# A change to a kernel

A Trainium2 kernel in raw Bass. Each change is traced through the code before it is run; then its result is given, and at the end why.

## The inputs

From the reference program:

~~~python
D_MODEL = 1024
BATCH = 1
SEQ = 512
DEPTH = 2
GRID_W = 64
CTX_LEN = 256
BRANCH = 256
MIX_WIDTH = 4 * BRANCH
CONV_K = 3
ATT_HEADS = 4
ATT_KV_HEADS = 2
HEAD_DIM = 64
ROPE_THETA = 10000.0
Q_BLOCK = 128
HG_HEADS = 4
HG_DK = BRANCH // HG_HEADS
HG_DV = BRANCH // HG_HEADS
HG_CHUNK = 64
FN_GROUPS = 4
FN_DIM = BRANCH // FN_GROUPS
EPS = 1e-6
IN_SPLITS = (256, 256, 256, 256,
             256, 128, 128, 256,
             256, 256, 256, 256, 256,
             256, 256)
IN_COLS = 3584
DEPTH_2 = 1
MEM_LEN = 256
ATTN_HEADS = 8
ATTN_KV_HEADS = 2
ATTN_HEAD_DIM = 64
ATTN_GROUP = ATTN_HEADS // ATTN_KV_HEADS
WINDOW = 128
ATTN_BLOCK = 128
DN_HEADS = 4
DN_HEAD_K = 128
DN_HEAD_V = 128
DN_CONV = 5
DN_CHUNK = 64
N_DIRS = 2
CROSS_HEADS = 4
CROSS_HEAD_DIM = D_MODEL // CROSS_HEADS
D_FF = -(-8 * D_MODEL // (3 * 256)) * 256
ATTN_WIDTH = ATTN_HEADS * ATTN_HEAD_DIM
DN_WIDTH = DN_HEADS * DN_HEAD_V
MIX_WIDTH_2 = ATTN_WIDTH + DN_WIDTH
_drawn_inputs = setup_inputs
def setup_inputs(seed=0):
    out = dict(first_inputs(seed))
    for name, value in second_inputs(seed + 1).items():
        if name != "x":
            out[name + "_2"] = value
    return out
def setup_inputs(seed=0):
    import zlib
    import numpy as np
    out = dict(_drawn_inputs(seed))
    spreads = {}
    factors = {'ctx': 6.41,
     'q_norm_g': 8.0,
     'k_norm_g': 8.0,
     'hgrn_lb': 4.22,
     'hgrn_norm_g': 2.711,
     'g_dn_out_2': 4.08,
     'attn_sink_2': 41.129,
     'g_mix_post_2': 3.407,
     'g_cross_pre_2': 4.478,
     'g_mem_2': 2.889,
     'g_cross_post_2': 12.92,
     'g_ffn_pre_2': 10.842,
     'g_ffn_post_2': 22.671}
    for name, (base, spread) in spreads.items():
        noise = np.random.default_rng([zlib.crc32(name.encode()), seed]).standard_normal(out[name].shape)
        drawn = base * np.exp(spread * noise) if base else spread * noise
        out[name] = __import__('jax').numpy.asarray(drawn.astype(out[name].dtype))
    for name, factor in factors.items():
        out[name] = (out[name] * factor).astype(out[name].dtype)
    return out
~~~

## The kernel

This version passes the check below. Parts that the changes do not touch are left out, as marked.

~~~python
from contextlib import ExitStack
import numpy as np
import concourse.bass as bass
from concourse import mybir
F32 = mybir.dt.float32
F32R = mybir.dt.float32r
I32 = mybir.dt.int32
ALU = mybir.AluOpType
ACT = mybir.ActivationFunctionType
AX = mybir.AxisListType
P = 128
D = 1024
# ... lines 13 to 15 left out
CH = 128
NCH, NLAT = TOK // CH, LAT // CH
EPS = 1e-6
DEPTH = 2
HD = 64
RING = 5
CHUNK = KT * P
HG_LEVELS = 6
# ... lines 24 to 31 left out
N_MOD = 3 * KT
MOD_FIRST = 2 * KT
N_GATE = N_MOD - MOD_FIRST
FOURIER_CHUNKS = {0: NLAT // 2 + 1, 1: NLAT // 2}
def chunk_plan():
    at, plan = 0, {}
# ... lines 38 to 63 left out
    at, out = 0, {}
# ... lines 65 to 68 left out
CONST_COLS, N_CONST = table([("ident", P), ("ones", P), ("pick", 2), ("pad", 62), ("ones_head", P), ("rot_pair", P), ("cos", LAT), ("sin", LAT),
# ... lines 70 to 80 left out
    at, plan = 0, {}
# ... lines 82 to 92 left out
def build(nc, tokens, mem, positions, weights, const_d, const2_d, par_d, out):
    with ExitStack() as ctx:
        def sb(name, shape, dt=F32):
            return ctx.enter_context(nc.sbuf_tensor(name, shape, dt))
        def sem(name):
            return ctx.enter_context(nc.semaphore(name))
# ... lines 99 to 118 left out
        wide_ps = ctx.enter_context(nc.psum_tensor("wide_ps", [P, 2, 1024], F32))
        pair_ps = ctx.enter_context(nc.psum_tensor("pair_ps", [P, 1024], F32))
        duo_ps = ctx.enter_context(nc.psum_tensor("duo_ps", [P, 1024], F32))
        xn_t = xn[:, :].rearrange("p (k t) -> p k t", k=KT)
        cst = {n: const[:, a:b] for n, (a, b) in CONST_COLS.items()}
# ... lines 124 to 127 left out
        row_max, neg_max, row_sum, row_inv = (small[:, 168 + 8 * n:176 + 8 * n] for n in range(4))
# ... lines 129 to 171 left out
        at_s, at_max, at_exp, at_p, at_pt_ps, at_pt, at_o_ps, at_out = (
            sem(n) for n in ("at_s", "at_max", "at_exp", "at_p", "at_pt_ps", "at_pt", "at_o_ps", "at_out"))
# ... lines 174 to 197 left out
        def keys_of(c):
            return (0, TOK) if c < NLAT else (LAT, TOK)
        ATT0 = {0: 0, 1: len(att_pairs(0))}
        ATT_TURNS = [3 if c < NLAT else 1 for ly in range(DEPTH) for _, c in att_pairs(ly)]
        TURN0 = [sum(ATT_TURNS[0:p]) for p in range(len(ATT_TURNS) + 1)]
        level_count = lambda ly, j, l, d: ((2 * ly + j) * HG_LEVELS + l) * 2 + d + 1
        qk_square, qk_root, qk_turned = root, qe_2[:, :], state_flat
        SILU_TILES = list(HQ) + [t + j for t in (HZ, AZ, FZ, CZ) for j in range(2)]
        def qk_tiles(ly):
            return [(AQ, width(ly, AQ)), (AQ + 1, width(ly, AQ)), (AK, TOK)]
        def hg_order(d):
# ... lines 209 to 214 stand in the diff
        ft_buf = xn[:, 2 * TOK:2 * TOK + 12 * 2 * P].rearrange("p (t f) -> p t f", f=2 * P)
        def ft_groups(ly):
            return [(s, j, 2 * g) for s in (0, 1)[:2 - ly] for j in range(2) for g in range((NLAT, 2)[s] // 2)]
        ft_units = lambda ly: [(s, j) for s in (0, 1)[:2 - ly] for j in range(2)]
        FT_GROUP0 = {0: 0, 1: len(ft_groups(0))}
        ft_group_count = lambda s, j: (2, 4, 5, 6)[2 * s + j]
        ft_bank = lambda s, j: (duo_ps, pair_ps)[s][:, 512 * j:512 * j + 512]
        ft_group_bank = lambda g: (pair_ps[:, :], wide_ps[:, 1, :])[g % 4 // 2][:, 512 * (g % 2):512 * (g % 2) + 512]
# ... lines 223 to 226 left out
        mod_ps = [duo_ps[:, 512 + 2 * N_MOD * ly:512 + 2 * N_MOD * (ly + 1)] for ly in range(DEPTH)]
        def mod_row_ps(ly, b):
            if ly == 0 and b < 4:
                return wide_ps[:, b % 2, 0:2 * P]
            if ly == 0 and b < KT:
                return pair_ps[:, 512 * (b % 2):512 * (b % 2) + 2 * P]
            return duo_ps[:, 768:1024]
        first_mod_ps = lambda b: duo_ps[:, 512 * (1 - b % 2):512 * (1 - b % 2) + 2 * MOD_FIRST]
# ... lines 235 to 262 left out
        tile_2 = place(22 * LAT).rearrange("p (n t) -> p n t", t=LAT)
# ... lines 264 to 310 left out
        row_max2, neg_max2, row_sum2, row_inv2, sink_e = (small[:, 212 + 4 * n:216 + 4 * n] for n in range(5))
# ... lines 312 to 359 left out
        WIN = [(i, c) for i in range(4) for c in range(NLAT)]
        win_bank = lambda n, r: wide_ps[:, n % 2, 512 * r:512 * r + 512]
        win_turned = pair_ps[:, :].rearrange("p (r t) -> p r t", r=2)
        win_stat = lambda v, n: v[:, 2 * (n % 2):2 * (n % 2) + 2]
        CROSS = [(hd, c) for hd in range(4) for c in range(NLAT)]
        def window_keys(c):
            a, b = max(c - 1, 0), min(c + 2, NLAT)
            return a * P, b * P, (a - c + 1) * P, (b - c + 1) * P
# ... lines 368 to 374 left out
        w_s, w_max, w_exp, w_p, w_pt_ps, w_pt, w_o_ps, w_out_s = (
            sem(n) for n in ("w_s", "w_max", "w_exp", "w_p", "w_pt_ps", "w_pt", "w_o_ps", "w_out"))
# ... lines 377 to 395 left out
        def _(sp):
# ... lines 397 to 412 left out
            with sp.Fori(0, turns) as turn:
                for s in range(RING):
                    sp.wait_ge(chunk_used, turn * RING + (lead - RING + s + 1))
                    sp.dma_start(ring[:, s, :], weights[turn * RING + (lead + s)]).then_inc(landed[s], 16)
# ... lines 417 to 425 left out
        def _(pool):
            def link(ins):
                pool_count[0] += 1
                ins.then_inc(pool_chain, 1)
                pool.wait_ge(pool_chain, pool_count[0])
# ... lines 431 to 449 left out
            def split_mix(ly):
# ... lines 451 to 456 left out
                pool.wait_ge(at_out, ATT0[ly] + len(att_pairs(ly)) // 2)
# ... lines 458 to 506 left out
            for n, c in enumerate(DN_CHUNKS):
                for d in range(2):
                    qk = dn_qk(dn_unit(d, chunk_at(d, c)))
                    pool.tensor_tensor(qk, qk, cst2[f"tri{d}"].unsqueeze(1).broadcast_to([P, 4, CH]), ALU.mult).then_inc(dn_qk_ready, 1)
# ... lines 511 to 520 left out
            pool.wait_ge(w_out_s, len(WIN))
# ... lines 522 to 535 left out
        def _(act):
            act_count = [0]
            def link(ins):
                act_count[0] += 1
                ins.then_inc(act_chain, 1)
                act.wait_ge(act_chain, act_count[0])
# ... lines 542 to 549 left out
            def inverse_root(dst, src, scale, done):
                logs_and_exps()
                link(act.activation(dst, src, ACT.Ln, bias=eps[:, 0:1], scale=scale))
                act.activation(dst, dst, ACT.Exp, scale=-0.5).then_inc(done, 1)
# ... lines 554 to 577 left out
            def evacuate(stage, tile, chunks, w, dst, func=ACT.Copy, rows=P, bank=None, at=0):
# ... lines 579 to 583 left out
                act.activation(dst, wide_ps[0:rows, g % 2 if bank is None else bank, at:at + w], func).then_inc(evacuated, 1)
# ... lines 585 to 606 left out
            def modulate(ly):
                for k in range(KT):
                    act.wait_ge(mod_ready, (2 * (k + 1), 2 * KT + 2)[ly])
                    act.wait_ge(scaled, 8 * ly + k + 1)
                    for s, (a, b) in enumerate(pieces(TOK)):
                        act.activation(xn_t[:, k, a:b], xn_t[:, k, a:b], ACT.Identity, bias=mod[:, ly, k, s:s + 1],
                                       scale=mod_scale[:, ly, k, s:s + 1]).then_inc(xn_ready, 1)
# ... lines 614 to 618 left out
            def lower_bounds():
                act.wait_ge(lb_ready, 1)
                act.activation(lb, lb_e, other(ACT.Sigmoid)).then_inc(lb_ready, 1)
                act.activation(lb_rest, lb_e, other(ACT.Sigmoid), scale=-1.0).then_inc(lb_ready, 1)
            def gates(ly, j, d):
                f, k, one = hg_f(d), hg_k(j, d), slice(2 * d + j, 2 * d + j + 1)
                ins = act.activation(f, k, other(ACT.Sigmoid))
                if ly == 0:
                    act.activation(k, k, ACT.Sigmoid, scale=-1.0).then_inc(hg_gate, 1)
# ... lines 628 to 631 left out
                act.activation(k, k, ACT.Copy, scale=lb_rest[:, one]).then_inc(hg_gate, 1)
# ... lines 633 to 660 left out
            def values_by_token(ly, j):
# ... lines 662 to 664 left out
                act.activation(hg_v, duo_ps[:, 0:TOK].rearrange("p (c f) -> p c f", c=NCH), ACT.Copy).then_inc(vt_ready, 1)
# ... lines 666 to 695 left out
            def attention_exps(ly, n):
                p, (a, b) = ATT0[ly] + n, keys_of(att_pairs(ly)[n][1])
                for r in range(2):
                    m = 2 * p + r
                    act.wait_ge(at_max, m + 1)
                    act.activation(pair_probs(p)[:, r * (b - a):(r + 1) * (b - a)], wide_ps[:, r, a:b], ACT.Exp,
                                   bias=neg_max[:, m % 4:m % 4 + 1], scale=HD ** -0.5,
                                   accum_out=row_sum[:, m % 4:m % 4 + 1]).then_inc(at_exp, 1)
            def attention(ly):
                act.wait_ge(vt_ps, 3 * ly + 3)
                act.activation(v_tok, pair_ps[:, 0:TOK].rearrange("p (c f) -> p c f", c=NCH), ACT.Copy).then_inc(vt_ready, 1)
# ... lines 707 to 723 stand in the diff
                if p >= 2:
                    act.wait_ge(at_o_ps, p - 1)
                act.activation(pair_probs_t(p)[:, 512 * q:512 * q + 512], turn_bank(g), ACT.Copy).then_inc(at_pt, 1)
            def fourier_copy(ly, g):
                act.wait_ge(ft_a_ps, FT_GROUP0[ly] + g + 1)
# ... lines 729 to 733 left out
            def output(ly):
                act.wait_ge(mod_ready, 2 * KT + 3)
                for n in range(KT):
# ... lines 737 to 753 left out
                    for s, (a, b) in enumerate(pieces(w)):
                        ins = act.activation(resid[:, n % 2, a:b], wide_ps[:, g % 2, a:b], ACT.Copy,
                                             scale=mod[:, ly, 2 * KT + n, s:s + 1])
# ... lines 757 to 860 left out
            def first_gate_steps():
                act.wait_ge(gate_step, G_SUM)
                logs_and_exps()
                act.activation(beta, ab[:, :, 8:16], ACT.Exp, scale=-1.0).then_inc(gate_step, 1)
                link(act.activation(g_soft, g_tok, ACT.Abs))
                link(act.activation(g_soft, g_soft, ACT.Exp, scale=-1.0))
                act.activation(g_soft, g_soft, ACT.Ln, bias=1.0).then_inc(gate_step, 1)
                act.activation(a_exp, prm["a_log"], ACT.Exp).then_inc(gate_step, 1)
            weight_leads("proj_2", 1)
            evacuate("ab_2", 0, PLAN["ab_2"] + 1, LAT, ab_rows, rows=32)
            for t in range(22):
# ... lines 872 to 875 left out
                if t == CUM_TILE + 1:
                    act.wait_ge(gate_step, G_CUM)
                    logs_and_exps()
                    act.activation(g_exp, g_neg, ACT.Exp, scale=-1.0).then_inc(gate_step, 1)
# ... lines 880 to 882 left out
                if 0 <= q < 12:
                    act.wait_ge(cv_sum, q + 1)
                    act.activation(tile_2[:, DQ2 + q, :], conv_y[q % 2], other(ACT.Silu)).then_inc(cv_ready, 1)
                n = t - DQ2 - 3
                if 0 <= n < 8:
# ... lines 888 to 890 left out
                    act.activation(l2_square[:, n % 2, :], tile_2[:, DQ2 + n, :], ACT.Square).then_inc(l2_sq, 1)
# ... lines 892 to 898 left out
            act.activation(v_tok[:, 0:NLAT, :], duo_ps[:, 0:LAT].rearrange("p (c f) -> p c f", c=NLAT), ACT.Copy).then_inc(v2_ready, 1)
            def window_transposed(n):
                a, b, _, _ = window_keys(WIN[n][1])
                act.wait_ge(w_pt_ps, n + 1)
                if n >= 2:
                    act.wait_ge(w_o_ps, n - 1)
                act.activation(probs_t(n)[:, 0:2 * (b - a)].rearrange("p (r t) -> p r t", r=2), win_turned[:, :, 0:b - a],
                               ACT.Copy).then_inc(w_pt, 1)
            for n in range(len(WIN) + 2):
# ... lines 908 to 911 left out
                a, b, _, _ = window_keys(WIN[n][1])
                act.wait_ge(w_max, n + 1)
                for r in range(2):
                    p = probs(n)[:, r * (b - a):(r + 1) * (b - a)]
                    one = slice(2 * (n % 2) + r, 2 * (n % 2) + r + 1)
                    act.activation(p, p, ACT.Exp, bias=neg_max2[:, one], accum_out=row_sum2[:, one]).then_inc(w_exp, 1)
                act.activation(win_stat(sink_e, n), win_stat(sink_e, n), ACT.Exp).then_inc(w_exp, 1)
# ... lines 919 to 924 left out
            for n, c in enumerate(DN_CHUNKS):
                for d in range(2):
# ... lines 927 to 936 left out
                    if c != chunk_at(d, 0):
                        if d and n >= 2:
                            act.wait_ge(dn_qg, DN_GROWN[n - 2])
                        act.activation(q_grow(0, c) if d == 0 else dn_grow(n), ps, ACT.Exp).then_inc(dn_grown, 1)
                    act.activation(s_decay[:, c, 4 * d:4 * d + 4], ps[:, :, last], ACT.Exp).then_inc(dn_g_used, 1)
                    act.wait_ge(act_chain, done)
                    act.activation(e, e, ACT.Exp, scale=-1.0).then_inc(dn_e_ready, 1)
# ... lines 944 to 951 left out
            for v in (tri_across, tri_straight):
                act.activation(v, zero[:, 0:1].broadcast_to([P, 2048]), ACT.Copy).then_inc(tri_placed, 1)
            for n in range(2):
                act.wait_ge(dn_p_ps, n + 1)
                act.activation(dn_corner(n), dn_bank(6 + n), ACT.Copy, scale=-1.0).then_inc(dn_p, 1)
# ... lines 957 to 985 left out
            def gained_leads(n, gain, before, stage):
                weight_leads(stage, 2)
                for k in range(KT):
                    act.wait_ge(x_ready, before + k + 1)
                    act.activation(as_r(lead_tile(k)[:, 0:LAT]), x_2[:, k, :], ACT.Copy, scale=prm[gain][:, k:k + 1]).then_inc(norm_lead, 1)
# ... lines 991 to 996 left out
            for m in range(len(CROSS) + 2):
# ... lines 998 to 1002 left out
                if m < len(CROSS):
                    one = slice(m % 4, m % 4 + 1)
# ... lines 1005 to 1007 left out
                    act.activation(probs(m)[:, 0:CTX], quad(m)[:, 0:CTX], ACT.Exp, bias=neg_max2[:, one],
                                   scale=256 ** -0.5, accum_out=row_sum2[:, one]).then_inc(c_exp, 1)
            closed("co", N_CROSS_POST, 1, "gu")
            gained_leads(N_FFN_PRE, "g_ffn_pre", KT, "gu")
            for t in range(44):
                if t:
                    leads_after("gu", t, "down")
                if t % 2 == 0:
                    act.wait_ge(evacuated, EVAC["gu"] + t + 1)
                    act.activation(tile_2[:, t // 2, :], tile_2[:, t // 2, :], other(ACT.Silu)).then_inc(ffn_gate, 1)
# ... lines 1018 to 1025 left out
            for i, (a, b) in enumerate(TOKEN_HALVES):
                act.wait_ge(last_half, i + 1)
                act.activation(y_2[:, KT - 1, a:b], wide_ps[:, g % 2, 512 * i:512 * i + b - a], ACT.Copy).then_inc(evacuated, 1)
# ... lines 1029 to 1035 left out
        def _(dve):
            dve_count = [0]
            def link(ins):
                dve_count[0] += 1
                ins.then_inc(dve_chain, 1)
                dve.wait_ge(dve_chain, dve_count[0])
            def modulation(ly):
                dve.wait_ge(mod_turned, len(MOD_BLOCKS))
                bias = prm["b_mod"][:, ly * N_MOD:(ly + 1) * N_MOD].unsqueeze(2).broadcast_to([P, N_MOD, 2])
                dve.tensor_tensor(mod[:, ly], mod_ps[ly].rearrange("p (n s) -> p n s", s=2), bias, ALU.add).then_inc(mod_ready, 1)
# ... lines 1046 to 1049 left out
            def first_modulation(b):
                dve.wait_ge(mod_turned, b + 1)
                bias = prm["b_mod"][:, b:b + KT + 1:KT].unsqueeze(2).broadcast_to([P, 2, 2])
                dve.tensor_tensor(mod[:, 0, b:b + KT + 1:KT], first_mod_ps(b).rearrange("p (n s) -> p n s", s=2)[:, b:b + KT + 1:KT], bias, ALU.add).then_inc(mod_ready, 1)
                dve.wait_ge(mod_ready, 2 * b + 1)
                dve.scalar_tensor_tensor(out=mod_scale[:, 0, b], in0=mod[:, 0, KT + b], scalar=1.0,
                                         in1=prm["norm_g"][:, b:b + 1].broadcast_to([P, 2]), op0=ALU.add, op1=ALU.mult).then_inc(mod_ready, 1)
            def first_gates():
                dve.wait_ge(mod_turned, len(MOD_BLOCKS))
                bias = prm["b_mod"][:, MOD_FIRST:N_MOD].unsqueeze(2).broadcast_to([P, N_GATE, 2])
# ... lines 1060 to 1081 left out
            def level(ly, j, l):
                w, b = width(ly, HQ[0]), 1 << l
                cols = 32 * len(chunk_list(ly))
                for d in range(2):
# ... lines 1086 to 1107 left out
                    dve.tensor_tensor(k, k, first(f, mine).broadcast_to([P, TOK // (2 * b), b]), ALU.mult).then_inc(lev_ready, 1)
# ... lines 1109 to 1125 left out
            def diagonal(ly, j):
# ... lines 1127 to 1129 left out
                dve.tensor_tensor(v, duo_ps[:, 0:w], v, ALU.mult).then_inc(hg_t, 1)
            def hgrn_out(ly, j):
# ... lines 1132 to 1135 left out
                o = proj[:, HI[j], 0:w].rearrange("p (c a t) -> p c a t", a=2, t=HD)
                ps = pair_ps[:, :].rearrange("p (a x) -> p a x", a=2)[:, :, 0:w // 2].rearrange("p a (c t) -> p c a t", t=HD)
# ... lines 1138 to 1147 left out
            def queries_keys(ly):
                for n, (t, w) in enumerate(qk_tiles(ly)):
# ... lines 1150 to 1155 left out
                    link(dve.tensor_tensor(qk_turned[:, 0:LAT], duo_ps[:, 0:LAT], cst["sin"], ALU.mult))
                    link(dve.tensor_tensor(x[:, 0:LAT], x[:, 0:LAT], cst["cos"], ALU.mult))
                    dve.tensor_tensor(x[:, 0:LAT], x[:, 0:LAT], qk_turned[:, 0:LAT], ALU.add).then_inc(qk_ready, 1)
            def attention_max(ly, n):
                p, (a, b) = ATT0[ly] + n, keys_of(att_pairs(ly)[n][1])
                for r in range(2):
                    m = 2 * p + r
                    one = slice(m % 4, m % 4 + 1)
                    dve.wait_ge(at_s, p + 1)
                    link(dve.tensor_reduce(row_max[:, one], wide_ps[:, r, a:b], AX.X, ALU.max))
                    dve.tensor_scalar(neg_max[:, one], row_max[:, one], -HD ** -0.5, None, ALU.mult).then_inc(at_max, 1)
            def attention(ly):
                pairs = att_pairs(ly)
# ... lines 1169 to 1182 stand in the diff
                        fourier_gate(ly, *ft_units(ly)[n - 1])
                    if n >= 3:
# ... lines 1185 to 1191 stand in the diff
                dve.wait_ge(ft_free, 4 * ly + 2 * s + j + 1)
                dve.tensor_tensor(fz, ft_sums(s, j), fz, ALU.mult).then_inc(ft_out, 1)
            def fourier(ly):
                for s, j in ft_units(ly):
                    h, y, t = ft_half(s), ft_bank(s, j), ft_sums(s, j)
                    back = bass.AP(tensor=t.tensor, offset=t.offset + 2 * h - 1, ap=[t.ap[0], [-1, h - 1]])
# ... lines 1198 to 1249 left out
            for ly in range(DEPTH):
# ... lines 1251 to 1289 left out
                dve.wait_ge(at_out, ATT0[ly] + len(att_pairs(ly)))
# ... lines 1291 to 1308 left out
            def half_turn():
# ... lines 1310 to 1312 left out
                turn = 2 * np.pi
# ... lines 1314 to 1358 left out
            dve.tensor_tensor(g_tok, ab[:, :, 0:8], prm["dt_bias"].unsqueeze(1).broadcast_to([P, NLAT, 8]), ALU.add).then_inc(gate_step, 1)
            dve.wait_ge(rope_table, 1)
            for n in range(5):
# ... lines 1362 to 1369 left out
                if n == 2:
                    dve.wait_ge(gate_step, G_CUM_PS)
                    for d in range(2):
                        dve.tensor_scalar(g_neg[:, :, 4 * d:4 * d + 4], duo_ps[:, 16 * d:16 * d + 16].rearrange("p (c n) -> p c n", c=NLAT),
# ... lines 1374 to 1377 left out
            for q in range(12):
                x, y = tile_2[:, DQ2 + q, :], conv_y[q % 2]
# ... lines 1380 to 1396 left out
            for n in range(len(WIN) + 4):
                if n < len(WIN):
                    i, c = WIN[n]
                    a, b, ma, mb = window_keys(c)
# ... lines 1401 to 1403 left out
                    for r in range(2):
                        one = slice(2 * (n % 2) + r, 2 * (n % 2) + r + 1)
                        link(dve.tensor_tensor_reduce(probs(n)[:, r * (b - a):(r + 1) * (b - a)], win_bank(n, r)[:, 0:b - a],
                                                      cst2["window"][:, ma:mb], HD ** -0.5, sinks[:, i, r:r + 1], ALU.add, ALU.max,
                                                      row_max2[:, one]))
                    link(dve.tensor_scalar(win_stat(neg_max2, n), win_stat(row_max2, n), -1.0, None, ALU.mult))
# ... lines 1410 to 1428 stand in the diff
                for d in range(2):
                    u = dn_unit(d, chunk_at(d, c))
                    last = CH - 1 if d == 0 else 0
                    kk, kq, e = by_head(dn_bank(2 + n % 2)), by_head(dn_bank(4 + n % 2)), dn_e(n, d)
                    dve.wait_ge(dn_kq_ps, n + 1)
                    dve.wait_ge(dn_e_ready, 2 * n + d + 1)
# ... lines 1435 to 1444 left out
            def squares_solved():
                dve.wait_ge(tri_placed, TRI_COPIED)
                dve.wait_ge(tri_turned, TRI_TURNED)
                link(dve.tensor_tensor(tri_pack, tri_pack, cst2["strict"].unsqueeze(1).broadcast_to([P, SQ, SQ]), ALU.mult))
                link(dve.transpose(tri_solve, tri_pack.rearrange("p m c -> p c m")))
                link(dve.memset(o_flat[:, 1024:2048:SQ + 1], 1.0))
                for j in range(1, SQ - 1):
# ... lines 1452 to 1454 left out
                    link(dve.tensor_tensor(tmp, tri_solve[:, j, j + 1:SQ].unsqueeze(1).broadcast_to([P, j, left]),
                                           tri_solve[:, 0:j, j:j + 1].broadcast_to([P, j, left]), ALU.mult))
                    link(dve.tensor_tensor(rows, rows, tmp, ALU.add))
                for n, (to, frm) in enumerate(((tri_across, tri_solve.rearrange("p c r -> p r c")), (tri_straight, tri_solve))):
                    dve.wait_ge(tri_placed, TRI_COPIED + n + 1)
                    for g, run in enumerate(SQUARE):
                        at = SQ * (g % 2)
                        dve.transpose(to[run].rearrange("p (m t) -> p t m", t=HD)[:, at:at + SQ, :], frm[run]).then_inc(tri_turned, 1)
            def half_masked(p):
                d = p % 2
                mask = cst2[f"inv{d}"].unsqueeze(1).broadcast_to([P, 8, HD])
                to_8 = lambda v: v.rearrange("p (n t) -> p n t", t=HD)
# ... lines 1467 to 1587 left out
            for m in range(len(CROSS) + 4):
                if m < len(CROSS):
                    one = slice(m % 4, m % 4 + 1)
                    dve.wait_ge(c_s, m + 1)
                    link(dve.tensor_reduce(row_max2[:, one], quad(m)[:, 0:CTX], AX.X, ALU.max))
                    dve.tensor_scalar(neg_max2[:, one], row_max2[:, one], -256 ** -0.5, None, ALU.mult).then_inc(c_max, 1)
                if 1 <= m <= len(CROSS):
                    n = m - 1
                    one = slice(n % 4, n % 4 + 1)
                    dve.wait_ge(c_exp, n + 1)
                    link(dve.reciprocal(row_inv2[:, one], row_sum2[:, one]))
                    dve.tensor_scalar(probs(n)[:, 0:CTX], probs(n)[:, 0:CTX], row_inv2[:, one], None, ALU.mult).then_inc(c_p, 1)
                if m >= 4:
# ... lines 1601 to 1603 left out
                    dve.tensor_copy(o_c[:, 2 * hd:2 * hd + 2, c * CH:(c + 1) * CH],
                                    duo_ps[:, 512 * (n % 2):512 * (n % 2) + 256].rearrange("p (e t) -> p e t", e=2)).then_inc(c_out, 1)
# ... lines 1606 to 1608 left out
            for t in range(22):
# ... lines 1610 to 1615 left out
                dve.tensor_tensor(tile_2[:, t, :], tile_2[:, t, :], up_2[t % 2], ALU.mult).then_inc(ffn_ready, 1)
# ... lines 1617 to 1629 left out
        def _(pe):
# ... lines 1631 to 1699 left out
            def last_close(half):
# ... lines 1701 to 1705 left out
                pe.matmul(ps, cst["ones"], squares(N_FFN_POST)[:, 1, a:b], start=False, stop=True).then_inc(sq_used, 1)
# ... lines 1707 to 1810 left out
            def scores(ly, j, l, d):
# ... lines 1812 to 1821 left out
                for c in chunk_list(ly):
                    for a, tokens_half in enumerate(HALF):
                        for r, rows in enumerate(HALF):
                            last = pe.matmul(score_bank(d, r)[tokens_half, 32 * c:32 * c + 32], hg_k(j, d)[rows, chunk_cols(c, a)],
                                             halves(hg_q(d)[rows, chunk_cols(c, a)], 1 << l)[:, :, 1 - d, :], start=True, stop=True,
                                             skip_group_check=True)
# ... lines 1828 to 1837 left out
            def carried(ly, j):
# ... lines 1839 to 1847 left out
                for a in range(2):
                    last = pe.matmul(out_bank(a)[:, 0:64], zero[0:1, :], cst["cos"][0:1, 0:64], start=False, stop=True,
                                     skip_group_check=True)
# ... lines 1851 to 1903 left out
            def query_key_sums(ly, tile):
# ... lines 1905 to 1907 left out
                if 1 <= n <= 3:
# ... lines 1909 to 1911 left out
                        pe.wait_ge(qk_ready, m)
                    pe.matmul(duo_ps[:, 0:LAT], cst["rot_pair"], proj[:, qk_tiles(ly)[n - 1][0], 0:LAT], start=True, stop=True).then_inc(qk_rot, 1)
                if n <= 2:
                    t, w = qk_tiles(ly)[n]
                    m = 3 * ly + n
                    pe.wait_ge(qk_sq, m + 1)
# ... lines 1918 to 1923 stand in the diff
                    for r in range(2):
                        rows = slice(64 * r, 64 * r + 64)
                        last = pe.matmul(wide_ps[:, r, a:b], proj[rows, AQ + i, c * CH:(c + 1) * CH],
                                         proj[rows, AK, a:b], start=True, stop=True)
# ... lines 1928 to 1935 stand in the diff
                    if n == 1:
                        pe.wait_ge(ft_free, (4, 6)[ly])
# ... lines 1938 to 1952 stand in the diff
                        if n >= 4:
                            pe.wait_ge(at_out, p - 3)
                        for t in range((b - a) // P):
                            for r in range(2):
                                at = r * (b - a) + t * P
                                last = pe.matmul(duo_ps[64 * r:64 * r + 64, 512 * (p % 2):512 * (p % 2) + CH],
                                                 v_tok[:, a // P + t, 64 * r:64 * r + 64], pair_probs_t(p - 2)[:, at:at + P],
                                                 start=t == 0, stop=t == (b - a) // P - 1, skip_group_check=True)
                        last.then_inc(at_o_ps, 1)
            def fourier(ly):
                chunk = PLAN[f"dft{ly}"]
                first = FT_GROUP0[ly]
                for g, (s, j, t0) in enumerate(ft_groups(ly)):
# ... lines 1966 to 1968 left out
                    for e in range(2):
                        last = pe.matmul(ft_group_bank(g)[:, 2 * P * e:2 * P * e + 2 * P],
                                         proj[:, FU + j, lo + (t0 + e) * P:lo + (t0 + e + 1) * P], cst["dft_ch"], start=True, stop=True)
# ... lines 1972 to 1974 left out
                for s in (0, 1)[:2 - ly]:
                    n_t, h = (NLAT, 2)[s], ft_half(s)
                    for j in range(2):
                        pe.wait_ge(ft_a, first + ft_group_count(s, j))
                        for tt in range(n_t):
# ... lines 1980 to 1982 left out
                            pe.matmul(ft_bank(s, j)[:, 0:h + 1], a[:, 0:P], wt[:, base:base + h + 1], start=tt == 0, stop=False,
                                      skip_group_check=True)
                            last = pe.matmul(ft_bank(s, j)[:, h + 1:2 * h], a[:, P:2 * P], wt[:, base + h + 1:base + 2 * h], start=False,
                                             stop=tt == n_t - 1, skip_group_check=True)
# ... lines 1987 to 1994 left out
                        else:
                            pe.matmul(ft_bank(s, j)[:, 0:64], zero[0:1, :], cst["cos"][0:1, 0:64], start=False, stop=True,
                                      skip_group_check=True).then_inc(ft_y_ps, 1)
# ... lines 1998 to 2111 left out
            for t in range(22):
# ... lines 2113 to 2124 left out
                if 0 <= n < 5:
# ... lines 2126 to 2130 left out
                    pe.matmul(pair_ps[:, 512 * (n % 2):512 * (n % 2) + LAT], cst2["rot_half"], tile_2[:, n, :], start=True,
                              stop=True).then_inc(rp_rot, 1)
                n = t - 11
                if 0 <= n < 8:
# ... lines 2135 to 2139 left out
                    pe.matmul(pair_ps[:, 512 * (n % 2):512 * (n % 2) + LAT], cst["ones"], l2_square[:, n % 2, :], start=True,
# ... lines 2141 to 2146 left out
            for c in range(NLAT):
                last = pe.transpose(duo_ps[:, c * CH:(c + 1) * CH], tile_2[:, AV2, c * CH:(c + 1) * CH], cst["ident"])
# ... lines 2149 to 2151 left out
            for n in range(len(WIN) + 3):
                if n < len(WIN):
                    i, c = WIN[n]
                    a, b, _, _ = window_keys(c)
                    if n >= 2:
                        pe.wait_ge(w_max, n - 1)
                    for r in range(2):
                        rows = slice(64 * r, 64 * r + 64)
                        last = pe.matmul(win_bank(n, r)[:, 0:b - a], tile_2[rows, i, c * CH:(c + 1) * CH], tile_2[rows, AK2, a:b],
                                         start=True, stop=True)
                    last.then_inc(w_s, 1)
# ... lines 2163 to 2169 stand in the diff
                        for t in range((b - a) // P):
# ... lines 2171 to 2176 stand in the diff
                    a, b, _, _ = window_keys(c)
                    pe.wait_ge(w_pt, m + 1)
                    if m >= 2:
                        pe.wait_ge(w_out_s, m - 1)
                    for t in range((b - a) // P):
                        for r in range(2):
                            at = r * (b - a) + t * P
                            last = pe.matmul(duo_ps[64 * r:64 * r + 64, 512 * (m % 2):512 * (m % 2) + CH],
                                             v_tok[:, a // P + t, 64 * r:64 * r + 64], probs_t(m)[:, at:at + P],
                                             start=t == 0, stop=t == (b - a) // P - 1, skip_group_check=True)
                    last.then_inc(w_o_ps, 1)
            def four(out_ap, lhs, rhs, **flags):
# ... lines 2189 to 2191 left out
            pe.wait_ge(w_out_s, len(WIN))
            pe.wait_ge(l2_ready, 8)
            pe.wait_ge(gate_step, G_DONE)
            for n, c in enumerate(DN_CHUNKS):
                run = slice(c * CH, (c + 1) * CH)
                wide = lambda v: v.broadcast_to([P, P])
# ... lines 2198 to 2203 left out
                four(by_head(dn_bank(2 + n % 2)), lambda hd: tile_2[:, DK2 + hd, run], lambda hd: tile_2[:, DK2 + hd, run])
                four(by_head(dn_bank(4 + n % 2)), lambda hd: tile_2[:, DK2 + hd, run], lambda hd: tile_2[:, DQ2 + hd, run]).then_inc(dn_kq_ps, 1)
                if n:
                    pe.wait_ge(dn_tok, n)
                for hd in range(4):
                    pe.transpose(by_head(dn_bank(6))[:, hd, :], tile_2[:, DK2 + hd, run], cst["ident"])
                for hd in range(4):
                    last = pe.transpose(by_head(dn_bank(7))[:, hd, :], tile_2[:, DV2 + hd, run], cst["ident"])
                last.then_inc(dn_tok_ps, 1)
            def half_products(p):
# ... lines 2214 to 2218 left out
                for m in range(8):
                    for rows in HALF:
                        last = pe.matmul(dn_bank(p % 2)[rows, HD * m:HD * m + HD], dn_lower(2 * p + m // 4)[rows, m % 4, rows],
                                         dn_inv_t(p)[rows, HD * m:HD * m + HD], start=True, stop=True, skip_group_check=True)
                last.then_inc(dn_y_ps, 1)
            def inverse_products(p):
# ... lines 2225 to 2231 left out
                for m in range(8):
# ... lines 2233 to 2236 left out
                    for rows in HALF:
                        last = pe.matmul(halves(dn_bank(4 + p % 2)[rows, at], SQ)[:, :, 1 - side, :], dn_half(p)[rows, at],
                                         halves(dn_inv(p)[rows, at], SQ)[:, :, 1 - side, :], start=True, stop=True,
                                         skip_group_check=True)
# ... lines 2241 to 2262 left out
            for s in range(NLAT):
                at = [chunk_at(d, s) for d in range(2)]
                run = [slice(c * CH, (c + 1) * CH) for c in at]
                if s:
                    for d in range(2):
                        pe.wait_ge(dn_s, 2 * s + d - 1)
                        four(by_head(dn_bank(d)), lambda hd: tile_2[:, DK2 + hd, run[d]], lambda hd: s_dn[:, d, hd, :]).then_inc(dn_ks_ps, 1)
                    pe.wait_ge(dn_qg, DN_GROWN[NLAT - 1])
                    for d in range(2):
                        pe.wait_ge(dn_o, 2 * s + d - 1)
                        for hd in range(4):
                            pe.matmul(by_head(dn_bank(6 + d))[:, hd, :], s_dn[:, d, hd, :], q_grow(d, at[d])[:, hd, :], start=hd == 0, stop=False,
                                      skip_group_check=True)
# ... lines 2276 to 2289 left out
                for d in range(2):
                    u = dn_unit(d, s)
                    pe.wait_ge(dn_v, 2 * s + d + 1)
                    for hd in range(4):
                        last = pe.matmul(by_head(dn_bank(6 + d))[:, hd, :], dn_vn(d)[:, hd, :], dn_qk(u)[:, hd, :], start=s == 0, stop=True,
                                         skip_group_check=True)
# ... lines 2296 to 2413 left out
def level_masks(back):
    t = np.arange(HD)
    one = np.concatenate([half_mask(1 << l, back)[0:HD, 0:HD][:, ((t >> l) & 1) == (0 if back else 1)] for l in range(HG_LEVELS)], 1)
# ... lines 2417 to 2423 left out
def constants():
# ... lines 2425 to 2432 left out
    pairs = [(64 * h + 2 * i, 64 * h + 2 * i + 1) for h in range(2) for i in range(32)]
# ... lines 2434 to 2456 left out
    for ly in range(DEPTH):
# ... lines 2458 to 2510 left out
~~~

## The check

Each version is built for the chip and then run in the instruction-level simulator with its race detector on. The run must end, and the outputs must be finite and agree with the reference within bounds. A version can fail by a data race, a semaphore race, a deadlock, NaN or inf, wrong values, a read of memory that it has not written, or a refusal by the build. The simulator fills memory that was never written with NaN and refuses most reads of bytes that still belong to an earlier tile.

## Change 1, to the kernel above

~~~diff
--- before.py
+++ after.py
@@ -209,6 +209,7 @@
             return list(range(2 * NCH))[::-1] if d else [8, 9, 10, 11, 0, 1, 2, 3, 4, 5, 6, 7]
         pair_probs = lambda p: xn[:, 2 * TOK * (p % 2):2 * TOK * (p % 2) + 2 * TOK]
         pair_probs_t = lambda p: work[:, 2 * (p % 2):2 * (p % 2) + 2].rearrange("p n t -> p (n t)")
+        inverse_rows = lambda p: duo_ps[:, 512 * (p % 2) + CH * (1 + p // 2 % 2):512 * (p % 2) + CH * (2 + p // 2 % 2)]
         turn_bank = lambda g: pair_ps[:, 512 * (g % 2):512 * (g % 2) + 512]
         probs = lambda m: xn[:, TOK * (m % 3):TOK * (m % 3) + TOK]
         probs_t = lambda m: xn[:, TOK * (3 + m % 2):TOK * (4 + m % 2)]
@@ -707,17 +708,12 @@
                 pairs = att_pairs(ly)
                 for n in range(1, len(pairs) + 1):
                     p = ATT0[ly] + n
-                    turned_copy(p - 1, 0)
-                    for r in range(2):
-                        if n < len(pairs):
-                            a, b = keys_of(pairs[n][1])
-                            m = 2 * p + r
-                            act.wait_ge(at_max, m + 1)
-                            act.activation(pair_probs(p)[:, r * (b - a):(r + 1) * (b - a)], wide_ps[:, r, a:b], ACT.Exp,
-                                           bias=neg_max[:, m % 4:m % 4 + 1], scale=HD ** -0.5,
-                                           accum_out=row_sum[:, m % 4:m % 4 + 1]).then_inc(at_exp, 1)
-                        if r + 1 < ATT_TURNS[p - 1]:
-                            turned_copy(p - 1, r + 1)
+                    for q in range(min(2, ATT_TURNS[p - 1])):
+                        turned_copy(p - 1, q)
+                    if n < len(pairs):
+                        attention_exps(ly, n)
+                    if ATT_TURNS[p - 1] == 3:
+                        turned_copy(p - 1, 2)
             def turned_copy(p, q):
                 g = TURN0[p] + q
                 act.wait_ge(at_pt_ps, g + 1)
@@ -1169,14 +1165,9 @@
                 for n in range(1, len(pairs) + 3):
                     p = ATT0[ly] + n
                     if n <= len(pairs):
-                        a, b = keys_of(pairs[n - 1][1])
-                        for r in range(2):
-                            m = 2 * p - 2 + r
-                            one = slice(m % 4, m % 4 + 1)
-                            prob = pair_probs(p - 1)[:, r * (b - a):(r + 1) * (b - a)]
-                            dve.wait_ge(at_exp, m + 1)
-                            link(dve.reciprocal(row_inv[:, one], row_sum[:, one]))
-                            dve.tensor_scalar(prob, prob, row_inv[:, one], None, ALU.mult).then_inc(at_p, 1)
+                        both = slice(2 * ((p - 1) % 2), 2 * ((p - 1) % 2) + 2)
+                        dve.wait_ge(at_exp, 2 * p)
+                        dve.reciprocal(row_inv[:, both], row_sum[:, both]).then_inc(at_p, 1)
                     if n < len(pairs):
                         attention_max(ly, n)
                     if n <= len(ft_units(ly)):
@@ -1185,7 +1176,8 @@
                         i, c = pairs[n - 3]
                         az = proj[:, AZ + i, c * CH:(c + 1) * CH]
                         dve.wait_ge(at_o_ps, p - 2)
-                        dve.tensor_tensor(az, duo_ps[:, 512 * ((p - 3) % 2):512 * ((p - 3) % 2) + CH], az, ALU.mult).then_inc(at_out, 1)
+                        link(dve.tensor_tensor(az, duo_ps[:, 512 * ((p - 3) % 2):512 * ((p - 3) % 2) + CH], az, ALU.mult))
+                        dve.tensor_tensor(az, inverse_rows(p - 3), az, ALU.mult).then_inc(at_out, 1)
             def fourier_gate(ly, s, j):
                 a, b = ((0, LAT), (LAT, TOK))[s]
                 fz = proj[:, FZ + j, a:b]
@@ -1410,19 +1402,17 @@
                     dve.tensor_tensor(win_stat(sink_e, n), win_stat(neg_max2, n), sinks[:, i, :], ALU.add).then_inc(w_max, 1)
                 if 1 <= n <= len(WIN):
                     m = n - 1
-                    a, b, _, _ = window_keys(WIN[m][1])
                     dve.wait_ge(w_exp, 3 * m + 3)
                     link(dve.tensor_tensor(win_stat(row_sum2, m), win_stat(row_sum2, m), win_stat(sink_e, m), ALU.add))
-                    link(dve.reciprocal(win_stat(row_inv2, m), win_stat(row_sum2, m)))
-                    for r in range(2):
-                        one = slice(2 * (m % 2) + r, 2 * (m % 2) + r + 1)
-                        p = probs(m)[:, r * (b - a):(r + 1) * (b - a)]
-                        dve.tensor_scalar(p, p, row_inv2[:, one], None, ALU.mult).then_inc(w_p, 1)
+                    if m >= 3:
+                        dve.wait_ge(w_o_ps, m - 2)
+                    dve.reciprocal(win_stat(row_inv2, m), win_stat(row_sum2, m)).then_inc(w_p, 1)
                 if n >= 4:
                     m = n - 4
                     i, c = WIN[m]
                     dve.wait_ge(w_o_ps, m + 1)
-                    dve.tensor_copy(tile_2[:, i, c * CH:(c + 1) * CH], duo_ps[:, 512 * (m % 2):512 * (m % 2) + CH]).then_inc(w_out_s, 1)
+                    o = tile_2[:, i, c * CH:(c + 1) * CH]
+                    dve.tensor_tensor(o, duo_ps[:, 512 * (m % 2):512 * (m % 2) + CH], inverse_rows(m), ALU.mult).then_inc(w_out_s, 1)
             def heads(v):
                 return v.unsqueeze(2).broadcast_to([P, 4, CH])
             def lower_and_products(n, c):
@@ -1918,6 +1908,11 @@
                     for a, b in pieces(w):
                         last = pe.matmul(pair_ps[:, a:b], cst["ones_head"], qk_square[:, a:b], start=True, stop=True)
                     last.then_inc(qk_ms, 1)
+            def rows_reciprocal(v, p):
+                for r in range(2):
+                    at = 2 * (p % 2) + r
+                    pe.matmul(inverse_rows(p)[64 * r:64 * r + 64], v[:, at:at + 1].broadcast_to([P, HD]), cst["ident"], start=True, stop=True,
+                              skip_group_check=True)
             def attention_scores(ly, n):
                 i, c = att_pairs(ly)[n]
                 for a, b in ([(0, LAT)] if c < NLAT else []) + [(LAT, TOK)]:
@@ -1928,8 +1923,20 @@
                 last.then_inc(at_s, 1)
             def attention(ly):
                 pairs = att_pairs(ly)
+                def turn(p, q):
+                    g = TURN0[p] + q
+                    pe.wait_ge(at_exp, 2 * p + 1 if q == 0 and ATT_TURNS[p] == 3 else 2 * p + 2)
+                    if g >= 2:
+                        pe.wait_ge(at_pt, g - 1)
+                    for t in range(4):
+                        last = pe.transpose(turn_bank(g)[:, t * P:(t + 1) * P],
+                                            pair_probs(p)[:, 512 * q + t * P:512 * q + (t + 1) * P], cst["ident"])
+                    last.then_inc(at_pt_ps, 1)
                 for n in range(1, len(pairs) + 2):
                     p = ATT0[ly] + n
+                    ahead = 1 < n <= len(pairs) and ATT_TURNS[p - 1] == 3
+                    if ahead:
+                        turn(p - 1, 0)
                     if n < len(pairs):
                         pe.wait_ge(at_exp, 2 * p)
                         attention_scores(ly, n)
@@ -1938,15 +1945,12 @@
                         by_token(proj[:, AV, :], pair_ps, vt_ps)
                         pe.wait_ge(vt_ready, 3 * ly + 3)
                     if n <= len(pairs):
-                        for q in range(ATT_TURNS[p - 1]):
-                            g = TURN0[p - 1] + q
-                            pe.wait_ge(at_p, 2 * p - 1 if q == 0 and ATT_TURNS[p - 1] == 3 else 2 * p)
-                            if g >= 2:
-                                pe.wait_ge(at_pt, g - 1)
-                            for t in range(4):
-                                last = pe.transpose(turn_bank(g)[:, t * P:(t + 1) * P],
-                                                    pair_probs(p - 1)[:, 512 * q + t * P:512 * q + (t + 1) * P], cst["ident"])
-                            last.then_inc(at_pt_ps, 1)
+                        for q in range(ahead, ATT_TURNS[p - 1]):
+                            turn(p - 1, q)
+                        pe.wait_ge(at_p, p)
+                        if n >= 5:
+                            pe.wait_ge(at_out, p - 4)
+                        rows_reciprocal(row_inv, p - 1)
                     if n >= 2:
                         a, b = keys_of(pairs[n - 2][1])
                         pe.wait_ge(at_pt, TURN0[p - 1])
@@ -2163,7 +2167,7 @@
                 if 2 <= n <= len(WIN) + 1:
                     m = n - 2
                     a, b, _, _ = window_keys(WIN[m][1])
-                    pe.wait_ge(w_p, 2 * m + 2)
+                    pe.wait_ge(w_exp, 3 * m + 2)
                     if m:
                         pe.wait_ge(w_pt, m)
                     for r in range(2):
@@ -2171,6 +2175,10 @@
                             at = r * (b - a) + t * P
                             last = pe.transpose(win_turned[:, r, t * P:(t + 1) * P], probs(m)[:, at:at + P], cst["ident"])
                     last.then_inc(w_pt_ps, 1)
+                    pe.wait_ge(w_p, m + 1)
+                    if m >= 4:
+                        pe.wait_ge(w_out_s, m - 3)
+                    rows_reciprocal(row_inv2, m)
                 if n >= 3:
                     m = n - 3
                     i, c = WIN[m]
~~~

### Trace

1. The diff, hunk by hunk.
- New `inverse_rows(p)`: a 128-column strip of `duo_ps`, bank `p % 2`, columns 128..255 or 256..383 by `p // 2 % 2`.
- ACT `attention`: order of `turned_copy` and exps; semaphores `at_pt`, `at_exp`.
- DVE `attention`: one reciprocal over two columns of `row_inv`, one `at_p` per pair; probabilities are no longer scaled.
- DVE output: two multiplies into `az`, the second reading `inverse_rows`.
- DVE window: reciprocal without scaling, one `w_p` per unit, a `w_o_ps` wait; the output multiply reads two `duo_ps` strips.
- PE: new `rows_reciprocal`; new `turn`, with turn 0 moved before the scores; waits on `at_p` and `at_out`.
- PE window: transposes wait on `w_exp`; `rows_reciprocal` waits on `w_p` and `w_out_s`.

2. Arithmetic of `rows_reciprocal`. The stationary operand is `v[:, at:at + 1].broadcast_to([P, HD])`, K = 128, M = 64, and the moving operand is the 128-column identity. By `lhsT.T @ rhs`, output element [m, q] is v[q]. Rows 0..63 receive head 0's inverse and rows 64..127 head 1's. This matches the output layout `duo_ps[64 * r:64 * r + 64, ...]`, where columns are queries. Scaling after the values product is equivalent algebraically.

3. Counts. `at_exp` rises by two per pair, and `dve.wait_ge(at_exp, 2 * p)` covers pair p-1. `at_p` now rises once, and PE waits for `p`. For a 768-key pair, row 0 fills columns 0..767. Turn 0 reads 0..511, so `2 * p + 1` suffices. Turn 1 reads 512..1023 and waits for `2 * p + 2`. Window exps add two probability increments and one sink increment, so `3 * m + 2` covers both probability rows. These counts close.

4. Can the new order deadlock? For n = 2 PE makes turn 0 of pair 1, waits for `at_exp` 4, writes scores 2, then makes turns 1 and 2. ACT copies turns 0 and 1, then waits for maxima 2, then copies turn 2. DVE takes reciprocal 1 before maximum 2. Turn 2 needs only the copy of turn 0 (`at_pt, g - 1`), while ACT's exps need scores already issued. At a middle trip, n = 4 in layer 0, turn 0 of pair 3 needs the copy of the preceding pair's turn 1, which precedes ACT's next exps. The last trip, n = len(pairs) + 1, has only the output product, whose copies were already requested. No cycle appears.

5. Is `row_inv` overwritten while PE reads it? Pair 2 reuses pair 0's columns. DVE waits for pair 2's exps, which follow scores 2. Those are issued in PE trip 2, after `rows_reciprocal(row_inv, 0)` of trip 1. The Trainium skill's TensorE page says matmuls complete in program order, so the score increment covers the earlier read. In the window, the last reuse, m = 15, waits for `w_o_ps` 13. Output 12 is issued at PE trip 15, after the inverse matmul for 13. For m = 2 the new wait is absent; DVE's scores wait for unit 3 stands among the omitted lines 1401 to 1403, so that one reuse is not fully printed.

6. Are PSUM accumulation groups disturbed by `start=True`? The inverse for p-1 is issued before output p-2, in the other bank. The earlier same-bank output, p-3, ended in the previous trip. No group is open in that bank, and cleared bits do not erase finished data. This question closes.

7. Who reads that same bank while the inverse is written? Take layer 0, n = 5, p = 5.
- PE: `pe.wait_ge(at_p, p)`, then `pe.wait_ge(at_out, p - 4)`, then `rows_reciprocal(row_inv, p - 1)`. The values are `at_p >= 5` and `at_out >= 1`. It writes pair 4's strip, bank 0 of `duo_ps`, columns 128..255.
- DVE in trip 5: reciprocal 4 posts `at_p` 5, then maximum 5, then the output of pair 2, `duo_ps[:, 512 * ((p - 3) % 2):...]`, bank 0, columns 0..127. The second multiply reads bank 0, columns 256..383.
- The read of pair 2 increments `at_out` to 3. PE has waited only for 1, and `at_p` 5 was posted before that read.

8. Does another wait order them? PE's only turn of pair 4, turn 0, waits for exps 4 and for ACT's copy of pair 3's turn 1. That copy needs no read of output 2 by DVE. The score wait is `at_exp` 10, met before exps 5. The output product's `pe.wait_ge(at_out, p - 3)`, value 2, comes after the inverse matmul and would still not cover pair 2. Nothing printed orders the DVE read with the PE write. The strips differ in columns, but both cover all four quadrants of one bank. The Trainium skill's PSUM page says a TensorE write and a VectorE read in one bank and quadrant collide even at disjoint columns, and that guarding must be by bank. The alternating strip protects bytes only.

9. It already occurs at n = 3: PE writes pair 2's inverse into bank 0 after `at_p` 3, with no `at_out` wait, while DVE may be reading output 0 from bank 0. The window repeats it. At m = 4 PE waits for `w_out_s` 1, while DVE's read of unit 2 posts 3; units 2 and 4 share bank 0. `w_p` 5 comes from DVE trip 5, one trip before that read.

10. Operand legality. `dve.tensor_tensor(o, duo_ps[...], inverse_rows(m), ALU.mult)` has two PSUM tensor inputs. The Trainium skill's PSUM page allows at most one for VectorE, and says that the second is read as zeros without an error. On silicon every window output would become zero. Whether the builder refuses it is not shown. Attention avoids this form: each of its two multiplies has one PSUM input and `az` in SBUF, with `link` between them.

11. Weighing. Two faults stand. The bank conflict is met first in execution, in layer 0's attention, and is unordered on every schedule. The two-PSUM-input multiply is a later value fault, or a refusal if the builder checks it. The printed lines decide the ordering fault directly, so the forecast is a PSUM bank conflict reported as a data race, with a build refusal as the main alternative.

Verdict before the run: it fails with a data race (chance of passing: 12 in 100).

### Result

The version was refused by the build.

~~~text
AssertionError: tensor_tensor: in0 and in1 cannot both be in PSUM; an instruction reads at most one non-scalar input from PSUM (copy one to SBUF first)
  line 2516, in kernel: build(nc, *args, out)
  line 1031, in build: @block.vector
  line 1415, in _: dve.tensor_tensor(o, duo_ps[:, 512 * (m % 2):512 * (m % 2) + CH], inverse_rows(m), ALU.mult).then_inc(w_out_s, 1)
~~~

## Trying a fix

Step 10 found the refused form: at line 1415 of the message, `in0` and `in1` both lie in `duo_ps`. An SBUF copy must come between. The same patch closes the bank conflict of steps 7 and 9, where PE's `at_out` and `w_out_s` waits stop two counts short.

~~~diff
--- before.py
+++ after.py
@@ -1413,5 +1413,6 @@
                     dve.wait_ge(w_o_ps, m + 1)
                     o = tile_2[:, i, c * CH:(c + 1) * CH]
-                    dve.tensor_tensor(o, duo_ps[:, 512 * (m % 2):512 * (m % 2) + CH], inverse_rows(m), ALU.mult).then_inc(w_out_s, 1)
+                    link(dve.tensor_copy(o, duo_ps[:, 512 * (m % 2):512 * (m % 2) + CH]))
+                    dve.tensor_tensor(o, inverse_rows(m), o, ALU.mult).then_inc(w_out_s, 1)
             def heads(v):
                 return v.unsqueeze(2).broadcast_to([P, 4, CH])
@@ -1949,6 +1950,6 @@
                             turn(p - 1, q)
                         pe.wait_ge(at_p, p)
-                        if n >= 5:
-                            pe.wait_ge(at_out, p - 4)
+                        if n >= 3:
+                            pe.wait_ge(at_out, p - 2)
                         rows_reciprocal(row_inv, p - 1)
                     if n >= 2:
@@ -2177,6 +2178,6 @@
                     last.then_inc(w_pt_ps, 1)
                     pe.wait_ge(w_p, m + 1)
-                    if m >= 4:
-                        pe.wait_ge(w_out_s, m - 3)
+                    if m >= 2:
+                        pe.wait_ge(w_out_s, m - 1)
                     rows_reciprocal(row_inv2, m)
                 if n >= 3:
~~~

Each window multiply now has one PSUM input, and `link` orders it after the copy. PE waits for the previous output in the same bank before it writes an inverse. That output needs only scores already issued this trip and a product from the trip before, so the printed order shows no cycle. Left-out waits around `duo_ps` and the probability buffers remain the main risk, but the printed counts favour a pass. Chance of passing: 82 in 100.

The patched version passed the check.

The run confirms that the patched program builds and passes the check; it was not run on a chip. The patch cures the refusal. No run tested the two bank waits alone, and they give up the overlap of an inverse write with the same bank's previous output read. Copying the strip to SBUF would also serve. "needs only scores" is false: `dve.wait_ge(at_exp, 2 * p)` precedes that output too. The forecast left the left-out waits open.

## Why change 1 failed

The rule is the one that the message states and that the Trainium skill's PSUM page gives for VectorE: at most one tensor input of an instruction comes from PSUM. The builder applies it while it constructs the instruction. Before the change `dve.tensor_copy` had a single PSUM input, because the probabilities were already scaled in SBUF. Attention keeps to the rule through `az`, a slice of `proj`.

On a chip. The build refuses this version, so no program exists and nothing reaches a chip.

The trace in hindsight. Step 10 found the line and the rule but left its effect open: "Whether the builder refuses it is not shown." Step 11 then ranked the bank conflict as "met first in execution" and forecast a data race. That ranking did not decide the result, because a refusal at construction comes before any execution.

The ordering argument of steps 7 to 9 recounts correctly: for pair 4, PE waits for `at_out` 1 while DVE's bank 0 read of pair 2 posts 3. The failing version was never simulated, so no run shows whether the check detects this. In the patched version `pe.wait_ge(at_out, p - 2)` covers pair p-3, the last user of that bank, before `rows_reciprocal(row_inv, p - 1)`. In the window, `pe.wait_ge(w_out_s, m - 1)` precedes `rows_reciprocal(row_inv2, m)` and covers unit m-2.

To carry over. When a change moves a scale factor into PSUM, check the memory of both tensor inputs of each VectorE instruction that applies it. Rank an operand the build can refuse ahead of any ordering fault, since the build comes before the run.
